# A change to a kernel

A Trainium2 kernel in raw Bass. Each change is traced through the code before it is run; then its result is given, and at the end why.

## The inputs

From the reference program:

~~~python
D_MODEL = 1024
BATCH = 1
SEQ = 256
DEPTH = 2
CHUNK = 64
Q_BLOCK = 128
N_A_LAYERS = DEPTH // 2
N_B_LAYERS = DEPTH - N_A_LAYERS
CONV_WIDTH = 31
D_FF = 4 * D_MODEL
N_HEADS = 8
QK_NOPE_DIM = 128
QK_ROPE_DIM = 64
QK_HEAD_DIM = QK_NOPE_DIM + QK_ROPE_DIM
V_HEAD_DIM = 128
Q_LORA_RANK = 384
KV_LORA_RANK = 256
ROPE_BASE = 10000.0
RMS_EPS = 1e-6
LN_EPS = 1e-5
HEAD_DIM = 64
ROPE_DIM = HEAD_DIM // 4
ROPE_THETA = 500000.0
N_FOX_HEADS = 8
N_DSA_HEADS = 8
N_MOBA_HEADS = D_MODEL // HEAD_DIM
DSA_KV_RANK = 128
DSA_NOPE_DIM = HEAD_DIM - ROPE_DIM
DSA_V_DIM = HEAD_DIM
N_IDX_HEADS = 4
IDX_DIM = 64
DSA_TOPK_MAX = 256
MOBA_BLOCK = 256
MOBA_TOPB_MAX = 3
D_FF_2 = 2816
CONV_WIDTH_2 = 3
MOBA_Q_CHUNK = 16
EPS = 1e-6
N_EVEN = (DEPTH + 1) // 2
N_ODD = DEPTH // 2
FOX_WIDTH = N_FOX_HEADS * HEAD_DIM
DSA_WIDTH = N_DSA_HEADS * HEAD_DIM
EVEN_IN_DIM = sum(EVEN_SIZES)
ODD_IN_DIM = 3 * N_MOBA_HEADS * HEAD_DIM
_drawn_inputs = setup_inputs
def setup_inputs(seed=0):
    out = dict(first_inputs(seed))
    for name, value in second_inputs(seed + 1).items():
        if name != "x":
            out[name + "_2"] = value
    return out
def setup_inputs(seed=0):
    import zlib
    import numpy as np
    out = dict(_drawn_inputs(seed))
    spreads = {}
    factors = {'conv_b_pw1': 2.865,
     'conv_ln_b': 2.749,
     'mla_q_norm_g': 3.315,
     'attn_norm_2': 8.0,
     'ffn_norm_2': 8.0,
     'final_norm_2': 2.91,
     'b_fox_f_2': 5.232,
     'g_ckv_2': 8.0,
     'w_uk_2': 2.951,
     'conv_b_2': 8.0}
    for name, (base, spread) in spreads.items():
        noise = np.random.default_rng([zlib.crc32(name.encode()), seed]).standard_normal(out[name].shape)
        drawn = base * np.exp(spread * noise) if base else spread * noise
        out[name] = __import__('jax').numpy.asarray(drawn.astype(out[name].dtype))
    for name, factor in factors.items():
        out[name] = (out[name] * factor).astype(out[name].dtype)
    return out
~~~

## The kernel

This version passes the check below. Parts that the changes do not touch are left out, as marked.

~~~python
from contextlib import ExitStack
import numpy as np
import concourse.bass as bass
from concourse import mybir
P = 128
D = 1024
T = 256
DC = D // P
TT = T // P
D_FF = 4096
FC = D_FF // P
D_FF2 = 2816
# ... lines 13 to 24 left out
NOPE, ROPE = 128, 64
Q_RANK, KV_RANK = 384, 256
MOBA_HEADS = 16
HD = 64
ROPE2 = 16
IDX_HEADS = 4
TOPK = T // 4
CHUNK = 64
UNIT = 4096
HALF = UNIT // 2
SW = 256.0
SX = 4.0
SF = 1.0
INV = 1.0 / (SW * SX)
INVF = 1.0 / (SW * SF)
# ... lines 40 to 46 left out
EVEN_ITEMS = 21
# ... lines 48 to 50 left out
E_TURN = {n + 2: p for n, p in E_SCORES.items()}
E_OUT = {12: 0, 14: 1, 18: 2, 19: 3, 21: 4, 23: 5, 25: 6, 27: 7}
E_UP = {20: 3, 22: 4, 24: 5, 26: 6}
# ... lines 54 to 64 stand in the diff
SCORES_SLOT = {5: 0, 7: 1, 9: 2, 11: 3, 15: 4, 17: 5, 21: 6, 23: 7}
TURN_SLOT = {n + 2: c for n, c in SCORES_SLOT.items()}
OUT_SLOT = {n + 3: c for n, c in SCORES_SLOT.items()}
# ... lines 68 to 70 left out
def rope_item(n):
    group, r, _ = odd_item(n)
    return 4 * group + r if 0 <= n < ODD_ITEMS and r < 4 else None
ROPE_SLOT = {2: [0], 3: [1, 2], 4: [3]}
for _n in range(6, ODD_ITEMS):
# ... lines 76 to 83 left out
STREAM = [("pw1", 4), ("pw2", 2), ("ff1_0", 8), ("ff2_0", 8), ("kv", 1), ("dq", 1), ("ukv", 1), ("uq", 2),
          ("wo", 2), ("ff1_1", 8), ("ff2_1", 8), ("even", 6), ("oute", 2), ("up_0", 11), ("down_0", 8),
          ("odd", 6), ("outo", 2), ("up_1", 11), ("down_1", 8)]
FIRST = {}
UNITS = 0
for _name, _n in STREAM:
    FIRST[_name] = UNITS
    UNITS += _n
HALVES = 2 * UNITS
# ... lines 93 to 96 left out
SPREAD = {"mla": (1, 2 * FIRST["uq"] + 5, 2)}
def spread(kind, step, last):
    first, g, halves = SPREAD[kind]
# ... lines 100 to 107 left out
VCOL = {}
# ... lines 109 to 115 left out
CCOL = {}
# ... lines 117 to 125 left out
NORM_CHUNKS = dict(NORMS)
# ... lines 127 to 129 left out
    at, found = 0, {}
# ... lines 131 to 195 left out
def conformer_mla_fox_dsa_moba_kernel(nc, w_stream, vec_dram, const_dram, x_dram, pos_dram, out_dram):
    with ExitStack() as ctx:
# ... lines 198 to 201 left out
        staged = sb("staged", [P, 2, UNIT])
# ... lines 203 to 210 left out
        x_hi = sb("x_hi", [P, DC, T], F16)
        x_lo = sb("x_lo", [P, DC, T], F16)
        f_hi = sb("f_hi", [P, FC, T], F16)
# ... lines 214 to 234 left out
        logf_rows = sb("logf_rows", [P, TT, 2, 64])
# ... lines 236 to 241 left out
        LATE_SCALE = stat[:, 2, :]
        g_in = (f_hi[:, FC - DC:FC], f_lo[:, FC - DC:FC])
# ... lines 244 to 246 left out
        pack_hi, pack_lo = pack_weights(f_hi), pack_weights(f_lo)
# ... lines 248 to 250 left out
            "p (r h t) -> p r h t", r=PACK, h=2) for b in (qT, kT) for i in range(2)]
        u_rows = nc.dram_tensor("u_rows", (DC, P, U_ROW), F16, kind="Internal").ap()
        idx16 = idx[:].rearrange("p b n -> p (b n)").bitcast(F16)
# ... lines 254 to 259 stand in the diff
        def v(name, i=0, n=1):
            return vec[:, VCOL[name] + i:VCOL[name] + i + n]
        def k(name, n=None):
# ... lines 263 to 269 left out
        landed = [sem("landed_0"), sem("landed_1")]
        hi_split = sem("hi_split")
        lo_split = sem("lo_split")
# ... lines 273 to 292 left out
        late_ready = sem("late_ready")
# ... lines 294 to 302 left out
        product = {n: sem(f"{n}_product") for n, _ in STREAM}
        drained = {n: sem(f"{n}_drained") for n, _ in STREAM if n not in h_ready}
        u_product = [sem(f"u_{i}_product") for i in range(2)]
# ... lines 306 to 334 left out
        fox_logf = sem("fox_logf")
# ... lines 336 to 364 left out
        KINDS = {
            "mla": dict(heads=HEADS, latent=HEADS, terms=mla_terms, mask=lambda hd: k("mla_mask"), pair=False,
                        scale=float(NOPE + ROPE) ** -0.5, v=lambda hd, t: val[:, t, P * hd:P * hd + P]),
# ... lines 368 to 402 left out
        def _(sp):
            sp.dma_start(h[:], x_dram).then_inc(x_loaded, 16)
            early = CCOL["mla_mask"]
# ... lines 406 to 442 left out
            def early_unit(u):
                sp.wait_ge(lo_split, 2 * u - 2)
                sp.dma_start(staged[:, u % 2, :], w_stream[u]).then_inc(landed[u % 2], 16)
# ... lines 446 to 454 left out
            early_unit(6)
            early_unit(7)
# ... lines 457 to 464 left out
                sp.dma_start(out_dram[:, c, :], xn[:, c, :]).then_inc(stored, 16)
            sp.wait_ge(stored, 16 * DC)
        @block.tensor
# ... lines 468 to 478 stand in the diff
                return last
            def part(name, s, first, end, kc, xh, xl, c):
                for j in range(first, end):
                    out = ps[:, j, 0:T]
                    wh, wl = weights(s, (j * kc + c) * P, P)
                    pe.matmul(out, wh, xh[:, c, :], start=(c == 0), stop=False)
                    pe.matmul(out, wh, xl[:, c, :], start=False, stop=False)
                    last = pe.matmul(out, wl, xh[:, c, :], start=False, stop=(c == kc - 1))
                    if c == kc - 1:
                        last.then_inc(product[name], 1)
            def together(name, n, xh, xl, fresh):
                arrived(2 * FIRST[name] + (n - 1) // 2)
                for c in range(DC):
                    fresh(c)
                    part(name, FIRST[name] % 2, 0, n, DC, xh, xl, c)
            def rows(out, s, o, n, kc, xh, xl, t, fresh=None):
                for c in range(kc):
                    if fresh:
                        fresh(c)
                    wh, wl = weights(s, o + n * c, n)
# ... lines 499 to 509 left out
            def normed(name):
                def fresh(c):
                    pe.wait_ge(x_lo_ready, SPLIT_AT[name] + c + 1)
                return fresh
# ... lines 514 to 562 left out
            def begun(name):
                def fresh(c):
# ... lines 565 to 568 left out
            def hidden(ready, n):
                def fresh(c):
# ... lines 571 to 747 left out
            for half in range(2):
                for t in range(TT):
                    b = bank("ukv", n)
                    for c in range(2):
                        o = HALF + D * c + 512 * half
                        wh, wl = weights(u % 2, o, 512)
                        xh, xl = (y[:, 8 + c, P * t:P * t + P] for y in (f_hi, f_lo))
# ... lines 755 to 840 left out
            def even_out(p):
# ... lines 842 to 852 left out
                pe.wait_ge(drained["even"], 12 if c < 2 else 18)
# ... lines 854 to 859 left out
            def even_up(p):
                i = p - DSA_FIRST
                pe.wait_ge(o_lat, i + 1)
                for e in range(2):
                    pe.matmul(ps[64 * e:64 * e + 64, 7, 0:T], v("w_uv2", HD * (2 * i + e), HD), lats[:, e, :], start=True,
                              stop=True).then_inc(o_up, 1)
            def latent_queries(i):
                pe.wait_ge(turned, ROPE_AT["even"] + 5 + i)
                pe.wait_ge(heads["probsT"], 2 * i + 4)
                for e in range(2):
                    r = slice(64 * e, 64 * e + 64)
# ... lines 871 to 880 stand in the diff
                        if c == (5 if n == 3 else (1, 6)[e]):
                            pe.wait_ge(drained["even"], max(E_SWAP_ITEM[i] + 1, 3))
                            swap("even", i)
                    if n == 5 and c == 2:
                        pe.wait_ge(drained["even"], 4)
                        for t in range(TT):
                            last = pe.transpose(ps[:, 3, 32 * t:32 * t + 32], gate_rows[:, P * t:P * t + P],
                                                cst[32:64, CCOL["ident"] + 32:CCOL["ident"] + 64])
                        last.then_inc(gates_turned, 1)
                    if n in (5, 6) and c == 5:
# ... lines 891 to 909 stand in the diff
                        last.then_inc(fox_cum, 1)
                    if n in E_OUT and c == out_at:
                        if E_OUT[n] == 0:
                            pe.wait_ge(ckv_rows, 1)
                        even_out(E_OUT[n])
                    if n in E_LATENT and c == latent_at:
# ... lines 916 to 921 stand in the diff
                        even_turn(E_TURN[n])
                return fresh
            together("even", 3, x_hi, x_lo, begun("attn_0"))
            add_square("attn_0", DC - 1)
            for n in range(3, EVEN_ITEMS):
                if n % 2 == 0:
                    arrived(2 * u0 + n // 2)
                pe.wait_ge(drained["even"], n - 2 if n < 5 else n - 1)
                u, at = u0 + n // 4, HALF * (n // 2 % 2)
                out = ps[:, even_bank(n), 0:T]
                if even_place(n):
                    last = features(out, u % 2, at + D * (n % 2), DC, x_hi, x_lo, even_slot(n))
                else:
                    last = rows(out, u % 2, at, T, DC, x_hi, x_lo, n % 2, even_slot(n))
                last.then_inc(product["even"], 1)
            u0 = FIRST["oute"]
            def mixed(j, b, chunks, fresh=None):
                s, o = (u0 + j // 4) % 2, j % 4 * D
                for i, c in enumerate(chunks):
# ... lines 941 to 943 left out
                    wh, wl = weights(s, o + P * c, P)
                    xh, xl = (y[:, c, :] for y in o_in)
# ... lines 946 to 949 left out
            for j, chunks in enumerate(E_FIRST_PART):
                if j % 2 == 0:
                    arrived(2 * u0 + j // 2)
                if j < 2:
                    pe.wait_ge(drained["even"], EVEN_ITEMS - j)
                else:
                    pe.wait_ge(part_added, j - 1)
                mixed(j, (j + 1) % 2, chunks, even_slot(EVEN_ITEMS + j)).then_inc(part_product, 1)
            for j in range(DC):
# ... lines 959 to 961 left out
                mixed(j, bank("oute", j), rest).then_inc(product["oute"], 1)
            def glu_mlp(layer):
                up, down = f"up_{layer}", f"down_{layer}"
                u0, units = FIRST[up], dict(STREAM)[up]
                def unit(i, s):
                    for j in range(2):
                        pe.wait_ge(lo_split, i * 4 + (2 * (u0 + s) + j + 1))
                        n = 2 * s + j
# ... lines 970 to 981 stand in the diff
                with pe.Fori(1, units // 2) as i:
                    unit(i, 0)
                    unit(i, 1)
                unit(units // 2, 0)
                pe.wait_ge(drained[up], GC)
                pe.sem_inc(drained[down], 2)
                u0 = FIRST[down]
                with pe.Fori(0, dict(STREAM)[down] // 2) as i:
                    for s in range(2):
                        pe.wait_ge(lo_split, i * 4 + (2 * (u0 + s) + 2))
                        pe.wait_ge(drained[down], i * 2 + (s + 1))
                        features(ps[:, s, 0:T], (u0 + s) % 2, 0, GC, f_hi, f_lo,
                                 None if s else hidden(p_lo_ready[layer], GC)).then_inc(product[down], 1)
# ... lines 995 to 1027 left out
            def moba_slot(n):
                def fresh(c):
# ... lines 1030 to 1047 left out
            for n in range(ODD_ITEMS):
# ... lines 1049 to 1058 left out
                last.then_inc(product["odd"], 1)
            u0 = FIRST["outo"]
            for j in range(3):
                if j != 1:
                    arrived(2 * u0 + j // 2)
                if j < 2:
                    pe.wait_ge(drained["odd"], ODD_ITEMS - 1 + j)
                fresh = moba_slot(ODD_ITEMS + j)
                for c in range(DC - 2):
                    fresh(c)
                    part("outo", u0 % 2, j, j + 1, DC, *o_in, c)
            for c in range(DC - 2, DC):
                pe.wait_ge(heads["o_lo"], z + c + 1)
                part("outo", u0 % 2, 0, 3, DC, *o_in, c)
            linear("outo", 4, *o_in, done=3)
# ... lines 1074 to 1077 left out
        def _(act):
            def hi(g, s, at, n=HALF):
                o = HALF * (g % 2)
                if g:
                    act.wait_ge(landed[s], at)
                act.activation(w_hi[:, s, o:o + n], staged[:, s, o:o + n], ACT.Copy, scale=SW).then_inc(hi_split, 1)
# ... lines 1084 to 1090 stand in the diff
                act.wait_ge(landed[g // 2 % 2], 16 * (g // 4 + 1))
                ins = act.activation(w_hi[:, g // 2 % 2, o:o + QUARTER], staged[:, g // 2 % 2, o:o + QUARTER], ACT.Copy,
                                     scale=SW)
                if q == 3:
                    ins.then_inc(hi_split, 1)
# ... lines 1096 to 1099 left out
            def root(name):
                late = name in LATE
                act.wait_ge(summed, NORM_AT[name] + 1)
                if name in BY_TOKEN:
                    o, b = COLUMN.get(name, 0), SUM_BANK.get(name, 6)
                    dst, src = root_col[:, o:o + TT], ps[:, b:b + TT, 0]
                else:
                    dst, src = stat[:, 0, :], STAT
                act.activation(dst, src, ACT.Sqrt, bias=k("input_eps" if late else "rms_eps"),
                               scale=(INV ** -2 if late else 1.0) / (P * NORM_CHUNKS[name])).then_inc(rooted, 1)
            def square_last(name, norm, bank, scale, bias=0.0):
                act.wait_ge(product[name], DC)
                act.wait_ge(m_added, ADDED_AT[norm] + DC - 2)
                act.activation(sq[:, 1, :], ps[:, bank, 0:T], ACT.Square, scale=scale, bias=bias).then_inc(last_squared, 1)
            def begin(name, dst, ready, i, c, ahead=0):
                act.wait_ge(ready, i * 2 + (c + 1 + ahead))
                at = bass.ds(i * 2 + c, 1)
                act.activation(dst[:, at, :], h[:, at, :], ACT.Copy,
                               scale=vec[:, bass.ds(i * 2 + (VCOL["kv_in" if name == "mix_pre_1" else name] + c), 1)]
                               ).then_inc(x_hi_ready, 1)
                act.activation(sq[:, at, :], h[:, at, :], ACT.Square).then_inc(squared, 1)
            def exp_next():
                act.activation(unused[:], k("rms_eps"), ACT.Exp)
            def root_next():
                act.activation(unused[:], k("rms_eps"), ACT.Sqrt)
            def his(name, dst, first=0, end=None):
                base = SCALE_AT[name]
                for c in range(first, end or NORM_CHUNKS[name]):
                    act.wait_ge(scaled, base + c + 1)
                    act.activation(dst[:, c, :], xn[:, c, :], ACT.Copy, scale=SX).then_inc(x_hi_ready, 1)
            def evac(name, n, dst, scale=INV, cols=T):
                act.wait_ge(product[name], n + 1)
                act.activation(dst, ps[:, n % RING, 0:cols], ACT.Copy, scale=scale).then_inc(drained[name], 1)
            def behind(name, norm=None):
# ... lines 1134 to 1140 stand in the diff
                act.wait_ge(product[name], DC)
                split(2 * FIRST[name] + 7)
            def attention(kind, start=0, stop=None):
                spec, s, z = KINDS[kind], A[kind], EARLIER[kind]
                H, latent = spec["heads"], spec["latent"]
                for i in range(start, stop or length(kind)):
                    if i < H:
# ... lines 1148 to 1151 left out
                        for t in range(TT):
                            sl = slice(P * t, P * t + P * (t + 1))
                            last = act.activation(probs[:, i % 3, sl], scores[:, b, sl], ACT.Exp, bias=peak[:, b, 2 + t:3 + t],
# ... lines 1155 to 1157 left out
                    if 0 <= hd < H:
# ... lines 1159 to 1161 left out
                        act.activation(probsT[:, hd % 2, :], ps[:, (6, 2)[hd % 2], 0:SPAN], ACT.Copy).then_inc(
                            s["probsT"], 1)
                    for c, b, hd in ended(kind, i):
                        act.wait_ge(s["out"], z + hd + 1)
                        act.activation(x_hi[:, c, :], ps[:, b, 0:T], ACT.Copy, scale=SX).then_inc(s["o_hi"], 1)
# ... lines 1167 to 1183 left out
            for j in range(DC):
# ... lines 1185 to 1187 left out
                act.activation(m[:, 2 * (j % 2), :], ps[:, 2 * j % RING, 0:T], ACT.Sigmoid, bias=v("b_pw1", DC + j),
                               scale=INV).then_inc(drained["pw1"], 1)
# ... lines 1190 to 1192 left out
                act.activation(glu_parts[:, j % U_RING, 0, TAPS - 1:TAPS - 1 + T], m[:, 2 * (j % 2) + 1, :], ACT.Copy,
                               scale=INV * SX).then_inc(u_hi_ready, 1)
# ... lines 1195 to 1332 left out
            def weighted(i):
# ... lines 1334 to 1336 left out
                act.activation(scores[:, i % 2, :], ps[:, 4 + i % 2, 0:SPAN], ACT.Relu,
                               scale=float(HD) ** -0.5 * float(IDX_HEADS) ** -0.5).then_inc(dots_relu, 1)
            def even_exp(p):
                for e in range(2):
# ... lines 1341 to 1344 left out
                    for t in range(TT):
                        sl = slice(P * t, P * t + P * (t + 1))
# ... lines 1347 to 1349 left out
            def even_turned(p):
                for e in range(2):
# ... lines 1352 to 1354 left out
                    act.activation(probsT[:, e, :], ps[:, (6, 3)[e], 0:SPAN], ACT.Copy).then_inc(heads["probsT"], 1)
            def even_latent(i):
                for e in range(2):
                    act.wait_ge(q_lat, 2 * i + e + 1)
                    act.activation(qlatT[:, 2 * i + e, :], ps[:, (6, 3)[e], 0:T], ACT.Copy).then_inc(q_lat_ready, 1)
            def even_high(p):
# ... lines 1361 to 1364 left out
                act.activation(o_in[0][:, EVEN_PAIRS[p], :], ps[:, 7, 0:T], ACT.Copy, scale=SX).then_inc(heads["o_hi"], 1)
            even_evac(0)
            root("attn_0")
# ... lines 1368 to 1370 left out
            for n in range(4, EVEN_ITEMS + len(E_FIRST_PART)):
                if n <= EVEN_ITEMS:
                    even_evac(n - 1)
                if n == 5:
                    act.wait_ge(gates_turned, 1)
                    for t in range(TT):
                        last = act.activation(gates[:, t, :], ps[:, 3, 32 * t:32 * t + 12], ACT.Copy,
                                              scale=root_col[:, TT + t:TT + t + 1])
                    last.then_inc(gates_ready, 1)
                if n == 6:
# ... lines 1381 to 1398 stand in the diff
                    even_latent(E_LATENT[n])
                if n in E_OUT and dsa_pair(E_OUT[n]):
                    act.wait_ge(heads["out"], 2 * E_OUT[n] + 2)
                    act.activation(lats.rearrange("p e t -> p (e t)"), ps[:, 7, :], ACT.Copy).then_inc(o_lat, 1)
                if n in E_UP:
                    even_high(E_UP[n])
                if n in E_OUT and not dsa_pair(E_OUT[n]):
                    even_high(E_OUT[n])
                for half in E_SPLIT.get(n, ()):
# ... lines 1408 to 1412 left out
            def glu_mlp(layer, last_stage):
                up, down = f"up_{layer}", f"down_{layer}"
                act.wait_ge(product[("oute", "outo")[layer]], DC)
# ... lines 1416 to 1419 left out
                def pair(i, n, parts=(True, True)):
# ... lines 1421 to 1426 left out
                    if new:
                        act.wait_ge(drained[up], i * 4 + (n + 1))
                        wait_from(act, u_drained[layer], i * 4 + (n - 1))
                        act.activation(tmp[:, j, :], pad[:, j, 0:T], ACT.Identity,
                                       bias=vec[:, bass.ds(i * 4 + (VCOL[f"b_cv_{layer}"] + n), 1)],
                                       scale=vec[:, bass.ds(i * 4 + (VCOL[f"taps2_{layer}"] + n), 1)]).then_inc(
                            g_first[layer], 1)
                    if old:
                        act.wait_ge(u_drained[layer], i * 4 + n)
                        act.activation(f_hi[:, bass.ds(i * 4 + (n - 1), 1), :], tmp[:, 3 - j:4 - j, :], ACT.Copy,
                                       scale=SF).then_inc(p_hi_ready[layer], 1)
# ... lines 1438 to 1468 left out
            def odd_evac(n):
# ... lines 1470 to 1477 left out
                act.activation(val[:, r - 4, T * group:T * group + T], ps[:, n % 2, 0:T], ACT.Copy,
                               scale=root_col[:, TT + r - 4:TT + r - 3]).then_inc(drained["odd"], 1)
            def moba_exp(c):
                for hd in (2 * c, 2 * c + 1):
# ... lines 1482 to 1485 left out
                    for t in range(TT):
                        sl = slice(P * t, P * t + P * (t + 1))
# ... lines 1488 to 1490 left out
            def moba_turned(c):
                for hd in (2 * c, 2 * c + 1):
# ... lines 1493 to 1495 left out
                    act.activation(probsT[:, hd % 2, :], ps[:, (6, 3)[hd % 2], 0:SPAN], ACT.Copy).then_inc(heads["probsT"], 1)
            def moba_high(c):
                act.wait_ge(heads["out"], z + 2 * c + 2)
                act.activation(o_in[0][:, c, :], ps[:, 7, 0:T], ACT.Copy, scale=SX).then_inc(heads["o_hi"], 1)
            for n in range(1, ODD_ITEMS + 3):
                if n <= ODD_ITEMS:
                    odd_evac(n - 1)
                if n == 1:
                    root("attn_1")
                    exp_next()
# ... lines 1506 to 1508 left out
                    moba_exp(SCORES_SLOT[n - 1])
                if n in OUT_SLOT:
# ... lines 1511 to 1519 stand in the diff
            root("final")
        @block.gpsimd
        def _(pool):
# ... lines 1523 to 1530 left out
            def scale_gates(layer):
                pool.wait_ge(inverted, NORM_AT[f"ffn2_{layer}"] + 1)
                with pool.Fori(0, GC // 2) as i:
                    for j in range(2):
                        pool.wait_ge(g_silu[layer], i * 2 + (j + 1))
                        pool.tensor_tensor(tmp[:, j, :], tmp[:, j, :], LATE_SCALE, ALU.mult).then_inc(g_normed[layer], 1)
            def divide(kind, first, end):
                s, z = A[kind], EARLIER[kind]
                for hd in range(first, end):
                    pool.wait_ge(s["inv"], z + hd + 1)
                    for t in range(TT):
                        sl = slice(P * t, P * t + P * (t + 1))
                        last = pool.tensor_tensor(probs[:, hd % 3, sl], probs[:, hd % 3, sl],
                                                  peak[:, hd % 2, 6 + t:7 + t].to_broadcast([P, P * (t + 1)]), ALU.mult)
                    last.then_inc(s["norm"], 1)
# ... lines 1546 to 1580 left out
        def _(dve):
# ... lines 1582 to 1588 left out
            def lo(s, e, at, n=HALF):
                o = HALF * e
                dve.wait_ge(hi_split, at)
# ... lines 1592 to 1598 stand in the diff
                if name in BY_TOKEN:
                    o = COLUMN.get(name, 0)
                    dve.reciprocal(root_col[:, o + TT:o + 2 * TT], root_col[:, o:o + TT]).then_inc(inverted, 1)
                    return
                dve.reciprocal(LATE_SCALE if name in LATE else stat[:, 1, :], stat[:, 0, :]).then_inc(inverted, 1)
            def low(name, c, dst):
                dve.wait_ge(x_hi_ready, SPLIT_AT[name] + c + 1)
                dve.scalar_tensor_tensor(dst[1][:, c, :], h[:, c, :], v("kv_in" if name == "mix_pre_1" else name, c),
                                         dst[0][:, c, :], ALU.mult, ALU.subtract).then_inc(x_lo_ready, 1)
            def query_low(c):
                dve.wait_ge(q_in_hi, c + 1)
                dve.scalar_tensor_tensor(x_lo[:, c, :], h[:, c, :], v("mix_pre_1", c), x_hi[:, c, :], ALU.mult,
                                         ALU.subtract).then_inc(q_in_lo, 1)
            def x_lows(name, c, dst):
                dve.wait_ge(x_hi_ready, SPLIT_AT[name] + c + 1)
                dve.scalar_tensor_tensor(dst[1][:, c, :], xn[:, c, :], SX, dst[0][:, c, :], ALU.mult,
                                         ALU.subtract).then_inc(x_lo_ready, 1)
# ... lines 1616 to 1621 left out
            def scale(name, src, gain, dst, lag=1, meanwhile=None):
# ... lines 1623 to 1644 left out
            def evac(name, n, dst, scale=INV):
                dve.wait_ge(product[name], n + 1)
                dve.tensor_scalar(dst, ps[:, n % RING, 0:T], scale, None, ALU.mult).then_inc(drained[name], 1)
# ... lines 1648 to 1656 left out
            def into_m(name, norm):
                u0 = FIRST[name]
                chain(dve.memset(stat[:, 3, :], 0.0))
                for n in range(DC):
                    if n == DC - 1:
                        dve.wait_ge(last_squared, POSTS.index(norm) + 1)
                    if name == "pw2":
                        dve.wait_ge(product[name], n + 1)
# ... lines 1665 to 1668 left out
                    if n < DC - 1:
                        dve.wait_ge(drained[name], n + 1)
                        add_square(m[:, n:n + 1, :], n % 2, ADDED_AT[norm] + n)
                    if n % 2 and n < DC // 2:
# ... lines 1673 to 1687 stand in the diff
                dve.scalar_tensor_tensor(h[:, j, :], ps[:, (j + 1) % 2, 0:T], INV, h[:, j, :], ALU.mult, ALU.add).then_inc(
                    part_added, 1)
            def late_tables(r):
                step(dve.tensor_tensor(tmp[:, 0, :], cos2[:], r, ALU.mult))
                chain(dve.tensor_tensor(tmp[:, 1, :], sin2[:], r, ALU.mult))
            def rope(name, i):
                c_tab, s_tab = (k("cos"), k("sin")) if name == "mla" else (tmp[:, 0, :], tmp[:, 1, :])
                b, c = ROPES[name][i]
                at = ROPE_AT[name] + i
                dve.wait_ge(swapped, at + 1)
                t = tmp[:, 2 + at % 2, :]
                step(dve.tensor_tensor(t, ps[:, swap_bank(name, at), 0:T], s_tab, ALU.mult))
                chain(dve.tensor_tensor(b[:, c, :], b[:, c, :], c_tab, ALU.mult))
                dve.tensor_tensor(b[:, c, :], b[:, c, :], t, ALU.add).then_inc(turned, 1)
            def quarter(g, q):
                o = HALF * (g % 2) + QUARTER * q
                dve.wait_ge(hi_split, g + 1)
                at = (slice(None), g // 2 % 2, slice(o, o + QUARTER))
                ins = dve.scalar_tensor_tensor(w_lo[at], staged[at], SW, w_hi[at], ALU.mult, ALU.subtract)
                if q == 3:
                    ins.then_inc(lo_split, 1)
            def attention(kind):
                spec, s, z = KINDS[kind], A[kind], EARLIER[kind]
                H = spec["heads"]
                for i in range(length(kind)):
                    if i < H:
# ... lines 1714 to 1717 left out
                        for t in range(TT):
                            sl = slice(P * t, P * t + P * (t + 1))
# ... lines 1720 to 1892 left out
            rope("mla", 0)
# ... lines 1894 to 1896 left out
            for i in range(1, 5):
                rope("mla", i)
# ... lines 1899 to 1904 left out
            post("mix_post_1", "mix_1", "ffn_pre_1", (x_hi, x_lo))
            mlp(1)
            u0 = FIRST["even"]
# ... lines 1908 to 1914 stand in the diff
                    dve.wait_ge(dots_added, i)
                for t in range(TT):
                    sl = slice(P * t, P * t + P * (t + 1))
                    last = dve.scalar_tensor_tensor(idx[:, 0, sl], scores[:, i % 2, sl], gates[:, t, HEADS + i:HEADS + i + 1],
                                                    idx[:, 0, sl] if i else k("causal")[:, sl], ALU.mult, ALU.add)
                last.then_inc(dots_added, 1)
            def top8_of(n):
                a, b = idx[:, n % 2, :], idx[:, (n + 1) % 2, :]
                for t in range(TT):
                    sl = slice(P * t, P * t + P * (t + 1))
                    last = step(dve.max(top8[:, t, :], a[:, sl]))
                dve.wait_ge(dve_step, last)
                for t in range(TT):
                    sl = slice(P * t, P * t + P * (t + 1))
                    last = step(dve.match_replace(b[:, sl], top8[:, t, :], a[:, sl], TAKEN))
                dve.wait_ge(dve_step, last)
            def even_peak(p):
                for e in range(2):
# ... lines 1933 to 1936 left out
                    for t in range(TT):
                        sl = slice(P * t, P * t + P * (t + 1))
# ... lines 1939 to 1971 left out
            def forget_last():
# ... lines 1973 to 1975 left out
                for e in range(2):
                    last = step(dve.scalar_tensor_tensor(logf_rows[:, :, e, 32:32 + HEADS], z, 0.0, lost, ALU.min, ALU.subtract))
                dve.wait_ge(dve_step, last)
                for e in range(2):
                    dve.tensor_scalar(logf_rows[:, :, e, 0:HEADS], logf_rows[:, :, e, 32:32 + HEADS], -1.0, None,
                                      ALU.mult).then_inc(fox_logf, 1)
            def decay_parts():
                dve.wait_ge(fox_cum, 1)
                for dst, rows in ((decay_k[:], "key_rows"), (decay_base, "query_rows")):
# ... lines 1985 to 2000 stand in the diff
                if n == 7:
                    invert("g_ckv")
                    forget_last()
                    r = scale_there("g_ckv")
                    dve.scalar_tensor_tensor(kT[:, 5, :], kT[:, 4, :], v("g_ckv"), r, ALU.mult, ALU.mult).then_inc(scaled, 1)
# ... lines 2006 to 2012 stand in the diff
                if n - 1 in E_SCORES:
                    even_invert(E_SCORES[n - 1])
                for i in E_TOP8.get(n, ()):
                    top8_of(i)
                if n in E_UP:
                    even_low(E_UP[n])
# ... lines 2019 to 2023 left out
                for half in E_LOW_SPLIT.get(n, ()):
                    split(2 * u0 + half)
                if n > EVEN_ITEMS:
                    first_part(n - EVEN_ITEMS - 1)
            first_part(len(E_FIRST_PART) - 1)
            into_h("oute", "ffn2_0")
            def glu_mlp(layer):
                up, down = f"up_{layer}", f"down_{layer}"
# ... lines 2032 to 2034 left out
                dve.wait_ge(inverted, NORM_AT[f"ffn2_{layer}"] + 1)
# ... lines 2036 to 2101 left out
            def moba_peak(c):
                for hd in (2 * c, 2 * c + 1):
# ... lines 2104 to 2107 left out
                    for t in range(TT):
                        sl = slice(P * t, P * t + P * (t + 1))
# ... lines 2110 to 2113 left out
            def moba_invert(c):
                for hd in (2 * c, 2 * c + 1):
                    b = hd % 2
                    dve.wait_ge(heads["exp"], z + hd + 1)
                    if c:
                        dve.wait_ge(heads["norm"], z + hd - 1)
                    dve.reciprocal(peak[:, b, 6:8], peak[:, b, 4:6]).then_inc(heads["inv"], 1)
            def moba_low(c):
                dve.wait_ge(heads["o_hi"], z + c + 1)
                dve.scalar_tensor_tensor(o_in[1][:, c, :], ps[:, 7, 0:T], SX, o_in[0][:, c, :], ALU.mult,
                                         ALU.subtract).then_inc(heads["o_lo"], 1)
# ... lines 2125 to 2127 left out
            for n in range(2, ODD_ITEMS + 3):
                for i in ROPE_SLOT.get(n, ()):
                    rope("odd", i)
# ... lines 2131 to 2136 left out
                if n == ODD_ITEMS:
                    moba_low(OUT_SLOT[n])
                if n % 2 == 0 and 4 <= n <= ODD_ITEMS:
                    split(2 * u0 + n // 2 + 2)
# ... lines 2141 to 2146 stand in the diff
            r = scale_there("final")
            for c in range(DC):
                dve.scalar_tensor_tensor(xn[:, c, :], h[:, c, :], v("final", c), r, ALU.mult,
# ... lines 2150 to 2156 left out
def stream_of(a):
# ... lines 2158 to 2162 left out
    def fill(name, chunks, per_unit, first=0):
# ... lines 2164 to 2169 left out
    first, gate = woven(a["conv_w_pw1"][0])
    fill("pw1", [x for g, y in zip(gate, first) for x in (g, y)], 4)
    fill("pw2", columns(a["conv_w_pw2"][0]), 4)
    for layer in range(2):
# ... lines 2174 to 2203 left out
    for layer in range(2):
# ... lines 2205 to 2221 left out
    for layer in range(2):
# ... lines 2223 to 2260 left out
~~~

## The check

Each version is built for the chip and then run in the instruction-level simulator with its race detector on. The run must end, and the outputs must be finite and agree with the reference within bounds. A version can fail by a data race, a semaphore race, a deadlock, NaN or inf, wrong values, a read of memory that it has not written, or a refusal by the build. The simulator fills memory that was never written with NaN and refuses most reads of bytes that still belong to an earlier tile.

## Change 1, to the kernel above

~~~diff
--- before.py
+++ after.py
@@ -54,11 +54,13 @@
 E_LATENT = {15: 0, 17: 1, 19: 2, 21: 3}
 E_SWAP = {3: [0], 4: [1, 2], 5: [3], 14: [4], 15: [5], 16: [6], 19: [7]}
 E_SWAP_ITEM = (0, 1, 2, 3, 13, 14, 15, 18)
-E_SPLIT = {5: [4], 7: [5], 9: [6], 11: [7], 13: [8], 15: [9], 16: [10, 11], 18: [12], 20: [13], 22: [14], 24: [15]}
-E_LOW_SPLIT = {5: [4], 7: [5], 9: [6], 11: [7], 13: [8], 15: [9], 17: [10, 11], 19: [12], 21: [13], 23: [14], 25: [15]}
+E_SPLIT = {5: [4], 7: [5], 9: [6], 11: [7], 13: [8], 15: [9], 16: [10, 11], 18: [12], 20: [13], 22: [14], 24: [15], 26: [16],
+           27: [17]}
+E_LOW_SPLIT = {5: [3], 6: [4], 8: [5], 10: [6], 11: [7], 13: [8], 16: [9], 17: [10, 11], 19: [12], 21: [13], 23: [14], 25: [15],
+               27: [16, 17]}
 E_FIRST_PART = [[0, 1, 2, 4], [0, 1, 2, 4], [0, 1, 2, 4, 5], [0, 1, 2, 4, 5], [0, 1, 2, 4, 5, 6], [0, 1, 2, 4, 5, 6],
                 [0, 1, 2, 4, 5, 6, 7]]
-E_TOP8 = {8: (0, 1, 2), 9: (3,), 10: (4, 5), 12: (6, 7)}
+E_TOP8 = {8: (0, 1), 9: (2,), 10: (3, 4), 12: (5, 6, 7)}
 def dsa_pair(p):
     return DSA_FIRST <= p < FOX_LAST
 ODD_ITEMS = 24
@@ -254,6 +256,9 @@
         TAP_COLS = PACKS * PACK * DC
         taps_hi, taps_lo, copies16 = (idx16[:, 0:TAP_COLS], idx16[:, TAP_COLS:2 * TAP_COLS],
                                       idx16[:, 2 * TAP_COLS:2 * TAP_COLS + CPART * PACK])
+        early = [[b.rearrange("p c t -> p (c t)") for b in parts]
+                 for parts in ((x_hi[:], x_lo[:]), (f_hi[:, DC:2 * DC], f_hi[:, 2 * DC:3 * DC]))]
+        EARLY = {2 * FIRST[f"up_{layer}"] + e: early[e] for layer in range(2) for e in range(2)}
         ps = ctx.enter_context(nc.psum_tensor("ps", [P, 8, 512], F32))
         STAT = ps[:, 7, 0:T]
         SPREAD_SCALE = ps[:, 6, 0:T]
@@ -468,11 +473,12 @@
         def _(pe):
             def weights(s, o, n):
                 return w_hi[:, s, o:o + n], w_lo[:, s, o:o + n]
-            def features(out, s, o, kc, xh, xl, fresh=None):
+            def features(out, s, o, kc, xh, xl, fresh=None, home=None):
                 for c in range(kc):
                     if fresh:
                         fresh(c)
-                    wh, wl = weights(s, o + P * c, P)
+                    at = slice(o + P * c, o + P * c + P)
+                    wh, wl = (home[0][:, at], home[1][:, at]) if home else weights(s, o + P * c, P)
                     pe.matmul(out, wh, xh[:, c, :], start=(c == 0), stop=False)
                     pe.matmul(out, wh, xl[:, c, :], start=False, stop=False)
                     last = pe.matmul(out, wl, xh[:, c, :], start=False, stop=(c == kc - 1))
@@ -871,10 +877,8 @@
                     pe.matmul(ps[:, (6, 3)[e], 0:T], vec[r, VCOL["w_uk2"] + P * i:VCOL["w_uk2"] + P * i + P], qT[r, 4 + i, :],
                               start=True, stop=True).then_inc(q_lat, 1)
             def even_slot(n):
-                up_at, scores_at, turn_at, out_at, latent_at = (1, 3, 5, 3, 5) if n < EVEN_ITEMS else (0, 1, 3, 2, 1)
+                up_at, scores_at, turn_at, out_at, latent_at = (1, 3, 5, 3, 5) if n < EVEN_ITEMS else (2, 1, 3, 2, 1)
                 def fresh(c):
-                    if n in E_UP and c == up_at:
-                        even_up(E_UP[n])
                     if n == 3 and c == 3:
                         spread_scale("attn_0", inverted, NORM_AT["attn_0"] + 1)
                     for e, i in enumerate(E_SWAP.get(n, ())):
@@ -891,19 +895,19 @@
                         pe.wait_ge(turned, ROPE_AT["even"] + 3)
                         dot(2 * n - 10)
                         dot(2 * n - 9)
-                    if n == 6 and c == 2:
+                    if n == 6 and c == 1:
                         pe.wait_ge(late_ready, 1)
                         sums("g_ckv")
                     if n == 7 and c == 1:
                         spread_scale("g_ckv", inverted, NORM_AT["g_ckv"] + 1)
-                    if n == 8 and c == 1:
+                    if n == 8 and c == 4:
                         pe.wait_ge(scaled, SCALE_AT["g_ckv"] + 1)
                         for t in range(TT):
                             last = pe.transpose(ps[:, 7, P * t:P * t + P], kT[:, 5, P * t:P * t + P], k("ident"))
                         last.then_inc(ckv_turned, 1)
-                    if n == 8 and c == 6:
+                    if n == 8 and c == 2:
                         pe.wait_ge(gates_ready, 1)
-                        pe.wait_ge(fox_logf, 1)
+                        pe.wait_ge(fox_logf, 2)
                         for t in range(TT):
                             last = pe.matmul(ps[:, 3, 0:T], logf_rows[:, t, :, :].rearrange("p e h -> p (e h)"),
                                              k("upto")[:, T * t:T * t + T], start=(t == 0), stop=(t == TT - 1))
@@ -916,6 +920,8 @@
                         latent_queries(E_LATENT[n])
                     if n in E_SCORES and c == scores_at:
                         even_scores(E_SCORES[n])
+                    if n in E_UP and c == up_at:
+                        even_up(E_UP[n])
                     if n in E_TURN and c == turn_at:
                         if E_TURN[n] == 0:
                             pe.wait_ge(fox_cum_ready, 2)
@@ -970,12 +976,14 @@
                         sl = (u0 + s) % 2
                         first = isinstance(i, int) and i == 0 and n == 0
                         wait_from(pe, drained[up], i * 4 + (n - 1))
-                        features(ps[:, j, 0:T], sl, 2 * j * DC * P, DC, *g_in,
-                                 normed(f"ffn2_{layer}") if first else None).then_inc(product[up], 1)
+                        early_unit = isinstance(i, int) and i == 0 and s == 0
+                        home, o = (EARLY[2 * u0 + j], 0) if early_unit else (None, 2 * j * DC * P)
+                        features(ps[:, j, 0:T], sl, o, DC, *g_in, normed(f"ffn2_{layer}") if first else None,
+                                 home).then_inc(product[up], 1)
                         if first:
                             sums(f"ffn2_{layer}")
                         wait_from(pe, u_drained[layer], i * 4 + (n - 1))
-                        features(ps[:, 2 + j, 0:T], sl, (2 * j + 1) * DC * P, DC, *g_in).then_inc(u_product[layer], 1)
+                        features(ps[:, 2 + j, 0:T], sl, o + D, DC, *g_in, None, home).then_inc(u_product[layer], 1)
                 pe.wait_ge(h_ready[("oute", "outo")[layer]], DC - RING + 1)
                 unit(0, 0)
                 unit(0, 1)
@@ -1084,7 +1092,11 @@
             def split(g):
                 if g == 0:
                     act.wait_ge(landed_early, 16)
-                if g < HALVES:
+                if g in EARLY:
+                    o = HALF * (g % 2)
+                    act.wait_ge(landed[g // 2 % 2], 16 * (g // 4 + 1))
+                    act.activation(EARLY[g][0], staged[:, g // 2 % 2, o:o + HALF], ACT.Copy, scale=SW).then_inc(hi_split, 1)
+                elif g < HALVES:
                     hi(g, g // 2 % 2, 16 * (g // 4 + (g > 0)), USED.get(g, HALF))
             def quarter(g, q):
                 o = HALF * (g % 2) + QUARTER * q
@@ -1134,7 +1146,7 @@
                 for n in range(DC):
                     if norm:
                         begin(norm, g_in[0], h_ready[name], 0, n)
-                    if n % 2 and n < (DC // 2 if norm else DC - 1):
+                    if n % 2 and n < DC - 1 and not norm:
                         act.wait_ge(product[name], n + 1)
                         split(2 * FIRST[name] + n // 2 + 4)
             def last_behind(name):
@@ -1381,18 +1393,18 @@
                     squares("g_ckv", kT[:, 4:5], lambda c: act.wait_ge(normed_rows, 1))
                     weighted(0)
                     weighted(1)
+                    root("g_ckv")
                     act.wait_ge(forget_sum, 1)
                     act.activation(logf[:, 2, :], logf[:, 1, :], ACT.Exp, scale=-1.0).then_inc(forget_parts, 1)
                 if n == 7:
-                    root("g_ckv")
                     act.wait_ge(forget_sum, 2)
                     act.activation(logf[:, 1, :], logf[:, 3, :], ACT.Ln).then_inc(forget_parts, 1)
                     weighted(2)
                     weighted(3)
+                    exp_next()
                 if n == 8:
                     act.wait_ge(ckv_turned, 1)
                     act.activation(ckvt[:].rearrange("p t r -> p (t r)"), ps[:, 7, 0:T], ACT.Copy).then_inc(ckv_rows, 1)
-                    exp_next()
                 if n - 1 in E_SCORES:
                     even_exp(E_SCORES[n - 1])
                 if n in E_LATENT:
@@ -1511,9 +1523,12 @@
                     moba_high(OUT_SLOT[n])
                 if n % 2 and 3 <= n < ODD_ITEMS:
                     split(2 * u0 + (n - 3) // 2 + 4)
+                if n == ODD_ITEMS:
+                    split(2 * u0 + ODD_ITEMS // 2 + 3)
                 if n in TURN_SLOT:
                     moba_turned(TURN_SLOT[n])
-            split(2 * u0 + ODD_ITEMS // 2 + 3)
+            for e in range(2):
+                split(2 * FIRST["outo"] + 4 + e)
             root_next()
             behind("outo", "ffn2_1")
             glu_mlp(1, True)
@@ -1592,7 +1607,12 @@
                 dve.scalar_tensor_tensor(w_lo[:, s, o:o + n], staged[:, s, o:o + n], SW, w_hi[:, s, o:o + n],
                                          ALU.mult, ALU.subtract).then_inc(lo_split, 1)
             def split(g):
-                if g < HALVES:
+                if g in EARLY:
+                    o = HALF * (g % 2)
+                    dve.wait_ge(hi_split, g + 1)
+                    dve.scalar_tensor_tensor(EARLY[g][1], staged[:, g // 2 % 2, o:o + HALF], SW, EARLY[g][0], ALU.mult,
+                                             ALU.subtract).then_inc(lo_split, 1)
+                elif g < HALVES:
                     lo(g // 2 % 2, g % 2, g + 1, USED.get(g, HALF))
             def invert(name):
                 dve.wait_ge(rooted, NORM_AT[name] + 1)
@@ -1673,15 +1693,12 @@
                         split(2 * u0 + n // 2 + 4)
                 dve.wait_ge(drained[name], DC)
             def into_h(name, norm):
-                u0 = FIRST[name]
                 for n in range(DC):
                     dve.wait_ge(product[name], n + 1)
                     dve.scalar_tensor_tensor(h[:, n, :], ps[:, n % RING, 0:T], INV, h[:, n, :], ALU.mult,
                                              ALU.add).then_inc(h_ready[name], 1)
                     if n:
                         low(norm, n - 1, g_in)
-                    if n % 2 and n < DC // 2:
-                        split(2 * u0 + n // 2 + 4)
                 low(norm, DC - 1, g_in)
             def first_part(j):
                 dve.wait_ge(part_product, j + 1)
@@ -1908,7 +1925,6 @@
             heads = A["even"]
             invert("attn_0")
             late_tables(scale_there("attn_0"))
-            dve.tensor_copy(LATE_SCALE, SPREAD_SCALE).then_inc(late_ready, 1)
             def weigh(i):
                 dve.wait_ge(dots_relu, i + 1)
                 if i:
@@ -1985,16 +2001,12 @@
                     dve.tensor_scalar(dst, ps[:, 3, 0:T], cst[:, CCOL[rows]:CCOL[rows] + 1],
                                       cst[:, CCOL[rows] + 1:CCOL[rows] + 2], ALU.mult, ALU.add).then_inc(fox_cum_ready, 1)
             for n in range(3, EVEN_ITEMS + len(E_FIRST_PART)):
-                if n == 4:
-                    rope("even", 1)
-                    split(2 * u0 + 3)
-                    rope("even", 2)
-                else:
-                    for i in E_SWAP.get(n, ()):
-                        rope("even", i)
-                if n == 5:
+                for i in E_SWAP.get(n, ()):
+                    rope("even", i)
+                if n == 3:
+                    dve.tensor_copy(LATE_SCALE, SPREAD_SCALE).then_inc(late_ready, 1)
+                if n == 6:
                     forget_first()
-                if n == 6:
                     weigh(0)
                     weigh(1)
                     forget_middle()
@@ -2006,7 +2018,7 @@
                     weigh(2)
                     weigh(3)
                     dve.wait_ge(dots_added, IDX_HEADS)
-                if n == 9:
+                if n == 8:
                     decay_parts()
                 if n in E_SCORES:
                     even_peak(E_SCORES[n])
@@ -2141,6 +2153,8 @@
                 if n in OUT_SLOT and n != ODD_ITEMS:
                     moba_low(OUT_SLOT[n])
             split(2 * u0 + ODD_ITEMS // 2 + 3)
+            for e in range(2):
+                split(2 * FIRST["outo"] + 4 + e)
             into_h("outo", "ffn2_1")
             glu_mlp(1)
             invert("final")
~~~

### Trace

**Step 1. Hunks in diff order.**
- Split tables: adds halves 16 and 17, and moves the DVE low splits of 3, 4, 5, 6 and 9. `E_TOP8` is regrouped.
- `EARLY`: homes for the first `up` unit of each layer, in `x_hi`/`x_lo` and `f_hi[:, 8:24]`.
- PE `features` gains `home`.
- `even_up` moves behind `even_scores`, with `up_at` 0 to 2 for late slots.
- PE items 6 and 8: new c positions; the `fox_logf` wait goes from 1 to 2.
- PE `unit` uses `home` for (0,0).
- ACT `split` gains the EARLY branch; `behind` loses splits when a norm is given.
- ACT `root("g_ckv")` and `exp_next()` move.
- ACT odd loop: the last split moves to n=24; two are added after the loop.
- DVE `split` gains its EARLY branch; `into_h` loses its splits.
- DVE: the LATE_SCALE copy moves behind rope 0, `forget_first` to 6, `decay_parts` to 8; two odd splits are added.

**Step 2. Indices of EARLY.** Summing STREAM gives even=45, oute=51, up_0=53, odd=72, outo=78, up_1=80. The keys are 106, 107, 160 and 161. With u0=45, halves 16 and 17 are 106 and 107. In the odd tail, `2 * FIRST["outo"] + 4 + e` is 160 and 161. The removed `behind`/`into_h` splits were `2*51 + n//2 + 4` for n=1,3, again 106 and 107 (160 and 161 for outo). Each half is therefore still split once. For `behind` without a norm, n=1,3,5 is unchanged.

**Step 3. Does the landed count match?** Unit 53 is the 27th unit on slot 1, and `16 * (106 // 4 + 1)` is 16*27. Unit 80 is the 41st on slot 0, and 160//4+1 is 41. Both are exact.

**Step 4. Can the DMA still feed these splits?** The printed `early_unit` waits `lo_split` 2u-2; the later DMA loop is left out. On that rule unit 53 needs 104, so DVE halves up to 103 (half 13, DVE n=21), before ACT n=26. Unit 80 needs 158, so half 157, DVE n=22. Unit 48 needs 94, and half 93 is now DVE n=5; ACT reads unit 48 at n=9. Unit 51 needs 100, and half 99 is DVE n=16; ACT half 12 is n=18. No cycle appears.

**Step 5. Low splits against PE arrivals.** PE item n (even) needs half n//2: item 6 needs 3 (DVE n=5), 8 needs 4 (n=6), 10 needs 5 (n=8), 12 needs 6 (n=10), 14 needs 7 (n=11), 16 needs 8 (n=13), 18 needs 9 (n=16), 20 needs 10 (n=17). Order 3,4,5,... is kept, so `lo_split` counts name the right halves. The question is whether DVE n=6 can stall on PE item 8; step 7 follows it.

**Step 6. PE reading the home.** Old offsets were `2*j*DC*P` and `(2*j+1)*DC*P`, that is 2048j and 2048j+1024. In the home, half j starts at 0, so `o`=0 and `o + D`=1024 inside 2048 columns. `isinstance(i, int) and i == 0 and s == 0` picks unit(0,0) only; unit(5,0) has i=5. The wait is `2*(u0+s)+j+1` = 107, 108, after DVE's low part, itself behind `hi_split` g+1. Hi and lo are both ordered before the matmul. F16 homes in SBUF are legal stationary operands.

**Step 7. The gate/forget/g_ckv chain as a possible deadlock.** PE item 6 starts after half 93 and drained 5. ACT n=6 evacuates 5, squares after `normed_rows` (writer left out), does weighted 0 and 1 (dots from PE item 5), then `root("g_ckv")`, which waits for PE item 6 c=1. That sum needs `late_ready`, set by DVE n=3. Then ACT waits `forget_sum` 1, from DVE's `forget_first` at n=6, ahead of `weigh(0)`. `forget_middle` then gets ACT's Exp. Nothing in DVE n=6 needs item 7, so half 4 follows.

DVE n=7 inverts g_ckv (rooted by ACT n=6), runs `forget_last` on ACT n=7's Ln, and takes the spread from PE item 7 c=1. Item 8 then has `fox_logf` 2 at c=2 and `scaled` at c=4, both from DVE n=7. `decay_parts` at n=8 waits `fox_cum`, issued at item 8 c=2, with no half needed in between. The chain runs forward.

**Step 8. `fox_logf` 2.** `forget_last` increments once per e, twice in all. The wait for 2 covers both writes of `logf_rows`; 2 is reachable.

**Step 9. LATE_SCALE copy behind rope 0.** Could bank 6 be rewritten first? `sums("g_ckv")` waits `late_ready`, and the g_ckv spread follows it. Rope 0 needs the swap at item 3 c=5, which waits drained 3, not `late_ready`. `swap_bank` is left out. Swap 0 issues two chunks after the spread on printed waits that do not cover DVE's reads for `late_tables`, so bank 6 for it would already collide; swaps 1 and 2 are not visible. Nothing printed shows a bank-6 rewrite.

**Step 10. `even_up` moved.** `fresh` must receive the position, since `turn_at` 3 is not in [0,1,2,4]; every late part has at least four positions, so 2 occurs. At n=22 it waits `o_lat`, from ACT n=21. `even_high` and `even_low` for that pair are at n=22 on their engines. Bank 7's `even_out` falls on odd n, so up and out do not meet in one slot.

**Step 11. Overwriting x_hi/x_lo.** PE reads them through item 20. ACT at n=26 has passed `even_evac(20)`, hence product 21. DVE's x_lo write waits that ACT instruction's increment. For layer 1, ACT has passed `odd_evac(23)`, product 24. Later writers (the next `begin`) come after up and down products.

**Step 12. Overwriting f_hi 8:24.** `g_in` is 24:32 and is untouched. GC is 22, so p chunks 8 to 21 are written into this home later: chunk 8 needs `u_drained` 9, and products leave PE in order, so unit 0's n=0,1 are long done. Layer 0's down reads finished before odd. Where `o_in` lies is left out; it coexists with x_hi during even and with g_in during `behind`, so it is neither, and chunks 0:8 would fit. An overlap with 8:24 is not shown.

**Step 13. Tail ordering.** ACT n=27: `even_high(7)` if not DSA, then half 17. PE part 6 needs `part_added` 5, from DVE n=26. DVE n=27 then waits half 17 and runs `first_part(5)`. In odd, ACT half 159 at n=24 overwrites unit 77, whose last item has been evacuated that same iteration. DVE does 159, 160, 161 in order.

**Step 14. Top-8 order.** 0 to 7 run in sequence with the last still at n=12; `dots_added` 4 is awaited at n=7, before round 0.

**Step 15. Weighing.** No printed line gives a fault. The riskiest access is the early write into x_hi and f_hi 8:24, closed against PE's earlier reads by the product waits ACT has passed (`even_evac(20)`, for layer 1 `odd_evac(23)`), while chunk order keeps the later p writes in f_hi behind PE's reads of the home; the hidden place of `o_in` and hidden swap banks leave some doubt, a data race being the likeliest failure. The forecast is a pass.

Verdict before the run: it passes the check (chance of passing: 80 in 100).

### Result

The version passed the check.

## Why change 1 passed

A near version failed with a data race:

~~~text
RaceCondition: Single-core race (core 0)
READ(logf_rows) without proper synchronization with prior op WRITE(logf_rows) which is DVE instruction #649, but this READ is only synchronized with DVE instructions through #648.
Prior Instruction I-10974 : DVE TensorScalarPtr out=[dt.float32@logf_rows_set+64:[[256, 128], [128, 2], [1, 8]]] in=[dt.float32@logf_rows_set+96:[[256, 128], [128, 2], [1, 8]], -1] op0=AluOpType.mult reverse0=False op1=AluOpType.bypass reverse1=False apply_transpose=False is_tensor_scalar_addr=False is_scalar_tensor_tensor=False is_tensor_tensor_scan=False negate_second_output=False  update:S[fox_logf]++1
[cut]
~~~

From that version to this one:

~~~diff
--- before.py
+++ after.py
@@ -908,5 +908,5 @@
                     if n == 8 and c == 2:
                         pe.wait_ge(gates_ready, 1)
-                        pe.wait_ge(fox_logf, 1)
+                        pe.wait_ge(fox_logf, 2)
                         for t in range(TT):
                             last = pe.matmul(ps[:, 3, 0:T], logf_rows[:, t, :, :].rearrange("p e h -> p (e h)"),
~~~

The place most easily broken is the PE read of `logf_rows` at item 8. `forget_last` ends by writing the two `e` planes with two `tensor_scalar` instructions, each adding 1 to `fox_logf`. The PE operand `logf_rows[:, t, :, :]` takes both planes.

In the passing kernel this read stood at `c == 6` behind `pe.wait_ge(fox_logf, 1)`. That count covers only the first write. What likely protected the second was the earlier wait in the same item, at `c == 1`: `pe.wait_ge(scaled, SCALE_AT["g_ckv"] + 1)`. On DVE the matching `scaled` increment comes after `forget_last()`.

The change puts the read at `c == 2` and that wait at `c == 4`, so the cover is gone. `pe.wait_ge(fox_logf, 2)` replaces it.

The near version differs only in waiting for 1. Its message names DVE #649, output offset 64, source offset 96, `update:S[fox_logf]++1`. With 64 elements per plane this is the `e` = 1 write, and the read is "only synchronized with DVE instructions through #648".

The rule, from code and message: for a reader of both planes a wait for the first increment alone is not enough; a wait for both increments, or for that of a later DVE compute instruction, covers both writes. The Trainium skill also ties a cross-engine dependency to a semaphore wait. The near version on a chip: not run; a stale plane is possible.

The trace in hindsight. The forecast was right. Step 8 decided it: two increments, a wait for 2, both writes covered. It did not see that the old count of 1 had leaned on the `scaled` wait, which the change moved behind the read.

Step 10 is false in "Bank 7's `even_out` falls on odd n": `E_OUT` has keys 12, 14, 18, 19, 21, 23, 25 and 27, three of them even. Its conclusion stands, since the `E_UP` keys are 20, 22, 24 and 26.

Step 4's DMA rule for later units, step 7's inner waits, step 9's swap banks and step 12's place of `o_in` rested on left-out lines or a guess. The pass settles those doubts for the checker, not for the chip.

To carry over. When a read moves ahead of another wait in its queue, check whether that wait was covering writes that the read's own semaphore count leaves out, and recount the increments per written plane.
